# A change to a kernel

A Trainium2 kernel in raw Bass. Each change is traced through the code before it is run; then its result is given, and at the end why.

## The inputs

From the reference program:

~~~python
D_MODEL = 1024
BATCH = 1
SEQ = 1024
DEPTH = 1
DEC_BATCH = 8
DEC_SEQ = 4
PAST_LEN = 8192
PAGE_SIZE = 128
D_MIX = D_MODEL
D_ATTN = D_MIX // 2
D_CONV = D_MIX - D_ATTN
HEAD_DIM = 64
N_HEADS = D_ATTN // HEAD_DIM
N_KV_HEADS = 2
GROUP = N_HEADS // N_KV_HEADS
KV_DIM = N_KV_HEADS * HEAD_DIM
WINDOW = 128
ATTN_BLOCK = WINDOW
WIN_BUF = min(WINDOW, PAST_LEN)
CONV_W = 3
IN_SPLITS = (D_ATTN, D_ATTN + KV_DIM, D_ATTN + 2 * KV_DIM,
             D_ATTN + 2 * KV_DIM + D_CONV, D_ATTN + 2 * KV_DIM + 2 * D_CONV)
IN_COLS = D_ATTN + 2 * KV_DIM + 3 * D_CONV
N_ADA = 6
PEER_HEADS = 8
N_KEYS = 128
N_EXPERTS = N_KEYS * N_KEYS
PEER_TOPK = 16
D_KEY = 256
D_HALF = D_KEY // 2
PEER_BLOCK = 256
EPS = 1e-6
NEG_INF = -1e30
kernel_name = 'hymba_conv_swa_peer_step'
_drawn_inputs = setup_inputs
def setup_inputs(seed: int = 0) -> dict:
    key = jax.random.key(seed)
    ks = jax.random.split(key, 20)
    def nrm(k, shape, scale):
        return jax.random.normal(k, shape, jnp.float32) * scale
    return {
        'x_prompt': nrm(ks[0], (BATCH, SEQ, D_MODEL), 1.0),
        'x_sample': nrm(ks[1], (DEC_BATCH, DEC_SEQ, D_MODEL), 1.0),
        'c_prompt': nrm(ks[2], (BATCH, D_MODEL), 1.0),
        'c_sample': nrm(ks[3], (DEC_BATCH, D_MODEL), 1.0),
        'cache_k': nrm(ks[4], (DEPTH, DEC_BATCH, WIN_BUF, N_KV_HEADS, HEAD_DIM), 1.0),
        'cache_v': nrm(ks[5], (DEPTH, DEC_BATCH, WIN_BUF, N_KV_HEADS, HEAD_DIM), 1.0),
        'state_conv': nrm(ks[6], (DEPTH, DEC_BATCH, CONV_W - 1, D_CONV), 1.0),
        'norm_mix_g': 1.0 + nrm(ks[7], (DEPTH, D_MODEL), 0.05),
        'norm_ffn_g': 1.0 + nrm(ks[8], (DEPTH, D_MODEL), 0.05),
        'w_ada': nrm(ks[9], (DEPTH, D_MODEL, N_ADA * D_MODEL), 0.5 * D_MODEL ** -0.5),
        'b_ada': nrm(ks[10], (DEPTH, N_ADA * D_MODEL), 0.01),
        'w_in': nrm(ks[11], (DEPTH, D_MODEL, IN_COLS), D_MODEL ** -0.5),
        'conv_w': nrm(ks[12], (DEPTH, CONV_W, D_CONV), CONV_W ** -0.5),
        'attn_sinks': nrm(ks[13], (DEPTH, N_HEADS), 1.0),
        'w_out': nrm(ks[14], (DEPTH, D_MIX, D_MODEL), D_MIX ** -0.5),
        'peer_wq': nrm(ks[15], (DEPTH, D_MODEL, PEER_HEADS * D_KEY), D_MODEL ** -0.5),
        'peer_keys': nrm(ks[16], (DEPTH, PEER_HEADS, 2, N_KEYS, D_HALF), D_HALF ** -0.5),
        'peer_u': nrm(ks[17], (DEPTH, N_EXPERTS, D_MODEL), D_MODEL ** -0.5),
        'peer_v': nrm(ks[18], (DEPTH, N_EXPERTS, D_MODEL), 1.0),
        'norm_final_g': 1.0 + nrm(ks[19], (D_MODEL,), 0.05),
    }
def setup_inputs(seed=0):
    import zlib
    import numpy as np
    out = dict(_drawn_inputs(seed))
    spreads = {}
    factors = {'attn_sinks': 4.31}
    for name, (base, spread) in spreads.items():
        noise = np.random.default_rng([zlib.crc32(name.encode()), seed]).standard_normal(out[name].shape)
        drawn = base * np.exp(spread * noise) if base else spread * noise
        out[name] = jnp.asarray(drawn.astype(out[name].dtype))
    for name, factor in factors.items():
        out[name] = (out[name] * factor).astype(out[name].dtype)
    return out
~~~

## The kernel

This version passes the check below. Parts that the changes do not touch are left out, as marked.

~~~python
from contextlib import ExitStack
import numpy as np
import concourse.bass as bass
from concourse import mybir
D = 1024
KT = D // 128
SEQ, NS, TS = 1024, 8, 4
NSAMP = NS * TS
T = SEQ + NSAMP
PT = SEQ // 128
TT = PT + 1
AHEAD = 3
DH, NH, NKV = 64, 8, 2
GRP = NH // NKV
# ... lines 15 to 19 left out
PH, NK, TOPK = 8, 128, 16
# ... lines 21 to 42 left out
def rows_of(t):
    return 128 if t < PT else NSAMP
ORDER = [0, 1, 2, 3, 4, 5] + [base + c for c in range(CT) for base in (6, 10, 14)]
LATER = PT - AHEAD
FIRST = 8 * AHEAD
CA = AHEAD * 128
NA = CA + NSAMP
NB = LATER * 128
HALF = ((0, 384), (384, NB))
EARLY = list(range(AHEAD)) + [PT]
# ... lines 53 to 59 stand in the diff
    parts = [("T", AHEAD - 1)] + [("X", t) for t in range(AHEAD, PT)] + [("Q", h) for h in range(PH)] + [("W", q) for q in range(4)]
    parts += [("I", 2 * pos + half) for pos in range(len(ORDER)) for half in range(2)] + [("VN", 1)]
    for blk in range(AHEAD, PT):
        n = 2 * blk
        parts += [("S", n), ("P", n - 1), ("V", blk - 1), ("S", n + 1), ("P", n)] if blk > AHEAD else [
            ("S", n), ("KN", 1), ("S", n + 1), ("UT", 1), ("P", n)]
# ... lines 66 to 73 stand in the diff
def v_slot(m, k):
    r = v_row(m, k)
    return k % RING if r is None else r % VMORE
def v_free(m, k):
    r, batch = v_row(m, k), m * NV + k // VB
    if r is None:
        return max(batch - 1, 0)
# ... lines 81 to 86 stand in the diff
EV = [sum(kind != "H0" for kind, _ in PIECES[:i]) for i in range(len(PIECES) + 1)]
BESIDE_AT = {(6 + q // 2, q % 2): [i for i in range(len(BESIDE)) if i * 24 // len(BESIDE) == q] for q in range(24)}
WB = len(BESIDE) + len(AFTER)
# ... lines 90 to 109 left out
def build(nc, a, out):
    ctx = ExitStack()
    with ctx:
        def sb(name, shape, dt=f32):
            return ctx.enter_context(nc.sbuf_tensor(name, shape, dt))
        def sem(name):
# ... lines 116 to 122 stand in the diff
            n = int(np.prod(shape))
            v = arena[0:p, off:off + n]
            if len(shape) == 2:
                v = v.rearrange("p (a b) -> p a b", a=shape[0])
            if len(shape) == 3:
                v = v.rearrange("p (a b c) -> p a b c", a=shape[0], b=shape[1])
            return v
# ... lines 130 to 142 left out
        modrow, brow, grow = R(27296, 3, 512), R(28832, 3, 512), R(30368, 512)
# ... lines 144 to 154 left out
        S = [R(48288, GRP, 256), R(45216, GRP, 256)]
        PTb = [R(49312 + 1024 * i, 2, 512) for i in range(2)]
# ... lines 157 to 163 stand in the diff
        h2T2 = R(18688, KT, 128)
# ... lines 165 to 170 left out
        acc, vTB = R(49568, NB), R(50208, NB)
# ... lines 172 to 180 stand in the diff
        h2r = R(37024, KT, 128)
        Yp, x2b, g2v, gfv = (R(38048 + D * i, D) for i in range(4))
# ... lines 183 to 185 left out
        h2T = [R(43168 + D * i, KT, 128) for i in range(2)]
# ... lines 187 to 190 left out
        h2TS = sb("h2TS", [128, KT, NSAMP])
        ident, sel = sb("ident", [128, 128]), sb("sel", [128, NSAMP])
# ... lines 193 to 195 left out
        utail = sb("utail", [128, CT, 16])
        q16 = sb("q16", [128, NS, 16])
# ... lines 198 to 204 stand in the diff
        smx, sden = sb("smx", [16, NS]), sb("sden", [16, NS])
        ses = sb("ses", [16, NS])
# ... lines 207 to 223 left out
        sinkS = sb("sinkS", [16, NKV])
        PS = ctx.enter_context(nc.psum_tensor("PS", [128, 8, 512], f32))
# ... lines 226 to 243 stand in the diff
        wq_ld = [sem(f"wq_ld{i}") for i in range(4)]
        sc_ld = [sem(f"sc_ld{i}") for i in range(2)]
        u_ld = [sem(f"u_ld{i}") for i in range(UBUFS)]
        v_ld = [sem(f"v_ld{i}") for i in range(VSEMS)]
        last_ld = [sem(f"last_ld{i}") for i in range(5)]
# ... lines 249 to 252 left out
        def zrow(t):
            return zq[min(t, PT - 1)].rearrange("p a b -> p (a b)")
        def x1_rows(t):
            return x1_d[t * 128:t * 128 + rows_of(t), :]
# ... lines 257 to 271 left out
        def _(sp):
# ... lines 273 to 309 left out
            for kv in range(NKV):
                sp.dma_start(woutA[kv * 64:(kv + 1) * 64, 0:4, :],
                             a["w_out"][kv * 256:(kv + 1) * 256, :].rearrange("(i d) c -> d i c", d=64)).then_inc(s["wout_ld"], 16)
            sp.dma_start(woutA[:, 4:8, :], a["w_out"][512:1024, :].rearrange("(k p) c -> p k c", p=128)).then_inc(s["wout_ld"], 16)
            load_win(12)
            load_win(13)
# ... lines 316 to 323 stand in the diff
                load_win(pos)
            wqv = a["peer_wq"].rearrange("(k p) c -> p k c", p=128)
            sp.wait_ge(s["pe_p2"], len(ORDER))
            for i in range(2):
                sp.dma_start(keysN[i], a["peer_keys"].rearrange("h q n c -> n (h q) c")[:, i * PH:(i + 1) * PH, :]).then_inc(s["keys_ld"], 16)
            sp.wait_ge(s["piece_pe"], len(BESIDE))
            for h in range(3):
                sp.dma_start(wqA[h], wqv[:, :, h * 256:(h + 1) * 256]).then_inc(wqA_ld[h], 16)
            def load_scores(m):
                sp.wait_ge(s["idx_ready"], m - 1)
                if m >= 8:
# ... lines 335 to 352 stand in the diff
            sp.dma_start(sc_d[2:8, :, :].rearrange("m p c -> p m c"), stages).then_inc(s["sc_st"], 16)
            sp.wait_ge(s["sc_st"], 16)
            def load_winB(pos):
                sp.wait_ge(s["piece_pe"], AT[("Q", PH - 3) if pos == 0 else ("Q", PH - 1) if pos < 3 else ("I", 2 * pos - 5)] + 1)
# ... lines 357 to 360 left out
            def load_unit(m):
                load_scores(m)
# ... lines 363 to 370 stand in the diff
            sp.wait_ge(x1_st[0], 16)
# ... lines 372 to 376 left out
            sp.dma_start(g2v, mod_d[0, 5 * D:6 * D].partition_broadcast(128)).then_inc(s["vec6_ld"], 16)
            sp.dma_start(gfv, a["norm_final_g"].partition_broadcast(128)).then_inc(s["vec6_ld"], 16)
# ... lines 379 to 412 stand in the diff
        def _(po):
            po.wait_ge(s["ticked"], 1)
            for j in range(4):
                po.dma_start(brow[32 * j:32 * j + 9, :, :],
                             a["b_ada"].rearrange("(g j c) -> j g c", g=3, j=4)[j].partition_broadcast(9)).then_inc(s["row_ld"], 16)
# ... lines 418 to 479 left out
            def gather_v(m, b):
                if m == 0 and b == 0:
# ... lines 482 to 489 stand in the diff
                    po.indirect_dma_start(
# ... lines 491 to 493 left out
            def gather_last():
                po.wait_ge(s["pe_qn"], (TT - AHEAD) * PH)
# ... lines 496 to 513 left out
        def _(pe):
# ... lines 515 to 536 left out
            def piece(i):
                kind, n = PIECES[i]
                pe.wait_ge(s["piece_ev"], EV[i])
                if kind == "VN":
                    src, count = (vTB, LATER) if n else (vT, AHEAD)
# ... lines 542 to 547 left out
                if kind == "KN" and n == 0:
                    pe.transpose(PS[0:NSAMP, 6, 0:128], vT[:, CA:NA], ident[:, :])
                    pe.transpose(PS[0:NSAMP, 6, 128:256], kT[:, SEQ:T], ident[:, :])
# ... lines 551 to 556 stand in the diff
                        last = pe.transpose(PS[:, 6 + m // 4, (m % 4) * 128:(m % 4 + 1) * 128], cKn[:, m, :], ident[:, :])
                if kind == "S":
                    blk, p = n // 2, n % 2 * 64
                    lo = 128 if blk == 0 else 0
# ... lines 561 to 620 left out
                if kind == "I":
                    pos, half = n // 2, n % 2
                    lo, hi = HALF[half]
# ... lines 624 to 631 left out
                if kind in ("H0", "H1"):
# ... lines 633 to 637 left out
                    for k in range(KT):
# ... lines 639 to 645 stand in the diff
            for i in range(4):
# ... lines 647 to 651 left out
            pe.wait_ge(s["mod_ev"], 1)
# ... lines 653 to 743 left out
            pe.wait_ge(s["qA_ev"], PH)
            def queries(t, h):
                i, r = (t - AHEAD) * PH + h, rows_of(t)
                if i:
# ... lines 748 to 755 stand in the diff
                    for k in range(KT):
                        last = mm(PS[:, 6, half * r:(half + 1) * r], wq[:, k, c * 128:(c + 1) * 128], rhs[:, k, :], start=k == 0, stop=k == KT - 1)
                last.then_inc(s["pe_qn"], 1)
            def scores(m):
                t, c, u = m // 8, m // 2 % 4, m % 2
                pe.wait_ge(s["qn_ev"], (t - AHEAD) * PH + HU * u + HU)
                if m > FIRST:
                    pe.wait_ge(s["sn_ev"], m - FIRST)
                for j in range(HU):
                    h = HU * u + j
                    for half in range(2):
# ... lines 767 to 772 stand in the diff
                if q == 0 and m % 2 == 0 and m >= 2:
# ... lines 774 to 800 left out
            pe.wait_ge(s["h2T_ev"], 2)
            for n in range(UNITS + 2):
                t, h = (n + 9) // 8, (n + 9) % 8
                for q in range(NV):
                    for i in gap(n, q)[:1]:
                        piece(i)
                    if q == 1 and n % 2 == 1 and n >= 3:
# ... lines 808 to 813 stand in the diff
                        scores(n + 2)
                    if q == NV - 1 and n == FIRST - 1 or q == 1 and n >= FIRST and t < TT:
# ... lines 816 to 823 left out
        def _(ac):
# ... lines 825 to 873 left out
            def load_wqA(j):
                h = j % PH
                ac.dma_start(wqA[j % 3], wqv[:, :, h * 256:(h + 1) * 256]).then_inc(wqA_ld[j % 3], 16)
            def x1_load(t):
                ac.dma_start(x1B[t % 2][0:rows_of(t), :], x_rows(t)).then_inc(x4_ld[t % 2], 16)
            def x1_store(t, src):
                ac.dma_start(x1_rows(t), src).then_inc(x1_st[t % 2], 16)
            def exps_of(n):
                ac.wait_ge(s["m_done"], n + 1)
                par, lo = n % 2, 128 if n < 2 else 0
                for h in range(GRP):
# ... lines 885 to 906 stand in the diff
                    ac.wait_ge(s["piece_pe"], i + 1)
                    if kind == "VN":
# ... lines 909 to 911 left out
                    last.then_inc(s["piece_ev"], 1)
                    late_exps(i)
                    ac.wait_ge(s["piece_ev"], EV[i + 1])
                    dst, src = {"VN": (out["v_prompt"], vnat[:, PT - 1, :]), "KN": (out["k_prompt"], kn7), "UT": (out["conv_prompt"], utP)}[kind]
                    ac.dma_start(dst, src).then_inc(s["late_st"], 16)
# ... lines 917 to 921 left out
                        ac.dma_start(wout[:, 4:8, :], a["w_out"][512:1024, :].rearrange("(k p) c -> p k c", p=128)).then_inc(s["woutB_ld"], 16)
# ... lines 923 to 929 stand in the diff
                if kind == "S" and n < 2 * AHEAD:
                    exps_of(n)
# ... lines 932 to 937 stand in the diff
                if kind == "H1":
                    r = rows_of(n)
                    last = act_(zrow(n)[0:r, :], PS[0:r, 6:8, :].rearrange("p b c -> p (b c)"), ACT.Copy)
                if kind == "X":
                    if n == AHEAD:
                        ac.wait_ge(s["pe_h2T"], 2)
# ... lines 944 to 968 left out
                if kind == "I":
                    ct, (lo, hi) = ORDER[n // 2], HALF[n % 2]
                    src = PS[:, 6 + n % 2, 0:hi - lo]
                    if ct in (4, 5) or ct >= 10:
                        dst = kT[:, CA + lo:CA + hi] if ct == 4 else vTB[:, lo:hi] if ct == 5 else cgB[ct % 2][:, lo:hi]
# ... lines 974 to 976 left out
                    else:
                        k = ct if ct < 4 else ct - 2
# ... lines 979 to 1011 stand in the diff
# ... lines 1012 to 1021 left out
            def spread(g):
# ... lines 1023 to 1030 stand in the diff
                ac.wait_ge(s["x1_done"], t + 1)
                square_sum(h2A[1] if t == 1 else zq[t].rearrange("p a b -> p (a b)"), x1A[t], 128, t % 2, s["ss4_done"])
# ... lines 1033 to 1040 stand in the diff
            piece(AT["K", 0])
            piece(AT["K", 1])
            take_h2(0)
            ac.wait_ge(s["h2T_ev"], 1)
            spread(0)
            def exps(m):
                par = m % 2
# ... lines 1048 to 1055 left out
            def take_first_scores(m):
                ac.wait_ge(s["pe_sA"], m + 1)
                dst = scb[m] if m < 2 else stage[m - 2]
# ... lines 1059 to 1069 left out
            def take_queries(t, h):
                i, r = (t - AHEAD) * PH + h, rows_of(t)
                ac.wait_ge(s["pe_qn"], i + 1)
                act_(qT4[t % 2][:, 2 * h:2 * h + 2, 0:r], PS[:, 6, 0:2 * r].rearrange("p (a b) -> p a b", a=2), ACT.Copy).then_inc(s["qn_ev"], 1)
            def take_scores(m):
# ... lines 1075 to 1080 stand in the diff
            def selectors(m):
                par = m % 2
# ... lines 1083 to 1097 left out
            for n in range(UNITS + 2):
# ... lines 1099 to 1120 left out
                    act_(sqw[:, :], epsb[:, :], ACT.Sqrt)
# ... lines 1122 to 1132 stand in the diff
                    take_queries(t, h)
                if n + 1 < UNITS:
                    exps(n + 1)
                if n == UNITS + 1 or (n >= 9 and n % 8 == 1):
                    f = PT if n == UNITS + 1 else (n - 9) // 8
                    ac.wait_ge(s["y_sum"], f + 1)
                    r = rows_of(f)
# ... lines 1140 to 1146 stand in the diff
                ve.drain()
                ve.scalar_tensor_tensor(t, y0, y0, ms, ALU.mult, ALU.mult)
# ... lines 1149 to 1155 stand in the diff
            ve.memset(ss9[:, :], 1.0)
# ... lines 1157 to 1167 left out
            def all_rms(b):
                root, ms, y, t = (rin9[:, i, BATCH[b]] for i in range(4))
# ... lines 1170 to 1234 left out
            def sample_soft2(kv):
# ... lines 1236 to 1242 left out
                ve.tensor_tensor(SS, SS, sden[:, :].unsqueeze(2).to_broadcast([16, NS, 160]), ALU.mult).then_inc(s["sp_done"], 1)
            def residual(t, ps, x1, g1):
                ve.tensor_tensor(ps, ps, g1, ALU.mult)
                if t >= AHEAD:
# ... lines 1247 to 1259 stand in the diff
                if before == "S" and m < 2 * AHEAD:
                    soft2(m)
                if i >= 2 and PIECES[i - 2][0] == "S" and PIECES[i - 2][1] >= 2 * AHEAD:
# ... lines 1263 to 1273 stand in the diff
                if kind == "I" and ORDER[n // 2] < 14:
                    return
                if kind == "S" and n >= 2 * AHEAD or kind == "H1":
                    ve.wait_ge(s["piece_ev"], EV[i + 1])
                else:
                    ve.wait_ge(s["piece_pe"], i + 1)
                if kind == "VN":
                    lo, hi = (AHEAD, PT) if n else (0, AHEAD)
# ... lines 1282 to 1284 left out
                if kind == "I":
# ... lines 1286 to 1291 left out
                    ve.tensor_tensor(uB[:, c, 2 + lo:2 + hi], PS[:, 6 + n % 2, 0:hi - lo], cgB[c % 2][:, lo:hi], ALU.mult).then_inc(s["piece_ev"], 1)
# ... lines 1293 to 1295 left out
                if kind == "KN" and n == 0:
                    ve.tensor_copy(vnat[0:NSAMP, PT, :], PS[0:NSAMP, 6, 0:128])
                    ve.tensor_copy(kn8, PS[0:NSAMP, 6, 128:256])
# ... lines 1299 to 1304 stand in the diff
                    par, kv, lo = n % 2, n % 2, 128 if n < 2 else 0
                    if n == 2 * AHEAD:
                        ve.wait_ge(s["biasB_ld"], 16)
                    bias = biasP[:, kv * GRP:(kv + 1) * GRP, lo:256]
                    if n < 2 * AHEAD:
                        ps = PS[:, 6:8, :].rearrange("p b (i c) -> p (b i) c", i=2)
                        ve.scalar_tensor_tensor(S[par][:, :, lo:256], ps[:, :, lo:256], DH ** -0.5, bias, ALU.mult, ALU.add).then_inc(s["piece_ev"], 1)
# ... lines 1312 to 1337 left out
                    return
# ... lines 1339 to 1349 stand in the diff
                if step in (5, 9):
# ... lines 1351 to 1369 left out
            for c in range(CT):
                ve.tensor_copy(utail[:, c, :].rearrange("p (n t) -> p n t", n=NS), uS[:, c, :, TS:TS + 2])
# ... lines 1372 to 1387 stand in the diff
            hP = PS[:, 4:6, :].rearrange("p b c -> p (b c)")
            cf = cand.rearrange("p a b -> p (a b)")
            def top(m, piece):
                par, sc = m % 2, scb[m % 2]
# ... lines 1392 to 1460 left out
            def gated(f):
# ... lines 1462 to 1472 left out
                ve.sem_inc(s["y_sum"], 1)
# ... lines 1474 to 1480 stand in the diff
            for n in range(UNITS + 2):
                f = PT if n == UNITS + 1 else (n - 9) // 8 if n >= 9 and n % 8 == 1 else None
                after = {2: gap(n, 0), 3: gap(n, 1)[:1], 4: gap(n, 1)[1:], 5: gap(n, 2)[:1], 6: gap(n, 2)[1:], 0: gap(n - 1, 3)}
                if n < UNITS:
                    if n % 2 == 0:
                        ve.wait_ge(s["rep_done"], n // 2 + 1)
                    for b in range(NU):
# ... lines 1488 to 1492 left out
                        if n == 0 and b == 6:
# ... lines 1494 to 1499 stand in the diff
                        normed(f)
# ... lines 1501 to 1522 left out
    return {"ident": np.eye(128, dtype=np.float32), "sel": np.tile(np.eye(NSAMP, dtype=np.float32), (4, 1)),
            "iota": np.tile(np.arange(TOPK, dtype=np.float32), (128, 1)), "alibi_p": alibi_p,
            "alibi_s": alibi_s.reshape(16, NKV, NS * 160)}
# ... lines 1526 to 1551 left out
~~~

## The check

Each version is built for the chip and then run in the instruction-level simulator with its race detector on. The run must end, and the outputs must be finite and agree with the reference within bounds. A version can fail by a data race, a semaphore race, a deadlock, NaN or inf, wrong values, a read of memory that it has not written, or a refusal by the build. The simulator fills memory that was never written with NaN and refuses most reads of bytes that still belong to an earlier tile. The race detector takes semaphore waits and drains, with what follows from them, as order. Queue order serves between TensorE's matmuls and transposes, except in the row-tile case below; on another engine it does not order a compute instruction's write after an earlier compute instruction's read, whatever the distance. It also counts as data races, when nothing orders them, two engines on one PSUM bank and 32-partition quadrant, reads included; two matmuls from different row tiles of one tiling mode into one bank and quadrant; and two Pool instructions in which different Q7 cores both read or both write the same 16 partitions, the cores being counted from each operand's start partition. A wait on an engine's compute instruction covers its earlier compute instructions. Most reads of SBUF or PSUM bytes last written under another tensor's name are refused, padding included.

## Change 1, to the kernel above

~~~diff
--- before.py
+++ after.py
@@ -53,7 +53,7 @@
 NORMED = EARLY + list(range(AHEAD, PT))
 BATCH = (slice(0, len(EARLY)), slice(len(EARLY), TT))
 BESIDE = [("VN", 0), ("KN", 0), ("CK", 0), ("S", 0), ("S", 1), ("SA", 0), ("SB", 0), ("P", 0), ("P", 1), ("V", 0), ("S", 2), ("SC", 0),
-          ("S", 3), ("SD", 0), ("P", 2), ("SA", 1), ("SB", 1), ("P", 3), ("V", 1), ("S", 4), ("SC", 1), ("S", 5), ("SD", 1), ("P", 4),
+          ("S", 3), ("M2", 0), ("SD", 0), ("P", 2), ("SA", 1), ("SB", 1), ("P", 3), ("V", 1), ("S", 4), ("SC", 1), ("S", 5), ("SD", 1), ("P", 4),
           ("P", 5), ("V", 2)]
 AFTER = [("UT", 0), ("K", 0), ("K", 1), ("K", 2)]
 def woven():
@@ -66,8 +66,8 @@
     parts += [("P", 2 * PT - 1), ("V", PT - 1)]
     for t in range(AHEAD, TT):
         parts += [("H0", t), ("H1", t)]
-        if t > AHEAD:
-            parts.append(("T", t - 1))
+        if t == AHEAD + 1:
+            parts.append(("T", AHEAD))
     return parts + [("T", TT - 1)]
 def v_row(m, k):
     return m * TOPK + k - FIRST * TOPK if m >= FIRST else None
@@ -81,6 +81,9 @@
     if r < RING:
         return batch - 1
     return FIRST * NV + (r - VMORE) // VB + 1 if r >= VMORE else 0
+def h2_of(t):
+    return t + 1 if t <= AHEAD else AHEAD + 2
+LATE = range(AHEAD + 1, PT)
 WOVEN = woven()
 PIECES = BESIDE + AFTER + WOVEN
 AT = {piece: i for i, piece in enumerate(PIECES)}
@@ -116,7 +119,7 @@
             return ctx.enter_context(nc.semaphore(name))
         mod_d = nc.dram_tensor("mod_d", (1 + NS, NADA * D), f32, kind="Internal").ap()
         x1_d = nc.dram_tensor("x1_d", (T, D), f32, kind="Internal").ap()
-        h2T_d = nc.dram_tensor("h2T_d", (PT, 128, D), f32, kind="Internal").ap()
+        h2T_d = nc.dram_tensor("h2T_d", (128, D), f32, kind="Internal").ap()
         sc_d = nc.dram_tensor("sc_d", (FIRST, 128, 2 * NK), f32, kind="Internal").ap()
         arena = sb("arena", [128, 51360])
         def R(off, *shape, p=128):
@@ -157,7 +160,7 @@
         woutA = R(8192, KT, D)
         keysN = [R(0, PH, 128), R(36000, PH, 128)]
         x1A, h2A = [R(27296 + D * i, D) for i in range(AHEAD)], [R(30368 + D * (i % 2), D) for i in range(AHEAD)]
-        vecA = [R(32416 + D * i, D) for i in range(3)]
+        g1A = R(32416, D)
         keysT, keysE = R(16640, 2 * PH, 128), R(44192, PH, 128)
         wqA = [R(45216 + 2048 * i, KT, 256) for i in range(3)]
         qA0, qA12 = R(40096, 2 * PH, 128), R(19712, 2 * PH, 256)
@@ -172,9 +175,9 @@
         utP = R(50848, DC, p=2)
         uB = R(27296, CT, NB + 2)
         wout = R(27296, KT, D)
-        vecB = [R(45216 + D * i, D) for i in range(3)]
-        vecS = [R(18688 + D * i, D, p=NSAMP) for i in range(3)]
-        x1B, h2B, h2Tst = [R(49312, D), R(25088, D)], R(48288, D), [R(50336, KT, 128), R(26112, KT, 128)]
+        g1B = R(45216, D)
+        g1S = R(18688, D, p=NSAMP)
+        x1B, h2B = [R(49312, D), R(25088, D)], R(48288, D)
         wq = R(18688, KT, PH * 256)
         scb = [R(35488 + 256 * i, 2, NK) for i in range(2)]
         dsel = [R(36000 + 512 * i, TOPK, GT) for i in range(2)]
@@ -198,7 +201,8 @@
         carry = sb("carry", [128, CT, 2])
         cwn = sb("cwn", [3 * CT, 128])
         cT = sb("cT", [128, KT, 9])
-        modT = sb("modT", [128, 2, KT, 9])
+        modT, modT2 = sb("modT", [128, 2, KT, 9]), sb("modT2", [128, 2, KT, 9])
+        rin2 = sb("rin2", [128, TT])
         ss, rinv = sb("ss", [128, 3, 2]), sb("rinv", [128, 2])
         ss9, rin9 = sb("ss9", [128, TT]), sb("rin9", [128, 4, TT])
         mx, negm, esk, rs = (sb(n, [128, 2, 4]) for n in ("mx", "negm", "esk", "rs"))
@@ -226,18 +230,16 @@
         names = """const_ld table_ld row_ld state_ld cache_ld bias_ld biasS_ld mod_st pe_modT hT_sc cexp_done ct_ps ct_done
             pe_mod mod_ev ss9_done h_done pe_hT hT_ev pe_p2 p2_evA p2_evD conv_step conv_done z_convA z_conv
             piece_pe piece_ev m_done e_done p_done sm_done se_done sp_done ticked q16_done utail_done carried convB_done woutB_ld biasB_ld late_st
-            wout_ld vecA_ld x1A_ld vecB_ld vecS_ld keys_ld pe_o x1_done ss4_done h2_done pe_h2T h2T_ev
+            wout_ld g1A_ld x1A_ld g1B_ld g1S_ld keys_ld pe_o x1_done ss4_done h2_done pe_h2T h2T_ev
             pe_qA qA_ev pe_sA sA_ev sc_st vec6_ld x1_ld g2s_ld
             idx_ready exp_done dots_done gelu_done w_ready diag_ready pv_done y_ev y_sum fin_rd fin_ss
-            y_out x1B_done pe_cmb rep_done h2r_ev out_st g1_ld pe_qn qn_ev pe_sn sn_ev""".split()
+            y_out x1B_done root_done h2S_done x1T_ld h2R_done pe_late late_ev h2T_st h2T_ld pe_cmb rep_done h2r_ev out_st g1_ld pe_qn qn_ev pe_sn sn_ev""".split()
         s = {n: sem(n) for n in names}
         wada_ld = [sem(f"wada_ld{i}") for i in range(8)]
         x_ld = [sem(f"x_ld{i}") for i in range(2)]
         win_ld = [sem(f"win_ld{i}") for i in range(4)]
         x4_ld = [sem(f"x4_ld{i}") for i in range(2)]
         x1_st = [sem(f"x1_st{i}") for i in range(2)]
-        h2T_st = [sem(f"h2T_st{i}") for i in range(2)]
-        h2T_ld = [sem(f"h2T_ld{i}") for i in range(2)]
         wqA_ld = [sem(f"wqA_ld{i}") for i in range(3)]
         winB_ld = [sem(f"winB_ld{i}") for i in range(3)]
         sc2_st = [sem(f"sc2_st{i}") for i in range(2)]
@@ -316,8 +318,8 @@
             sp.wait_ge(s["piece_ev"], EV[AT["SB", 0] + 1])
             load_sample_bias(1)
             sp.wait_ge(s["mod_st"], 16 * 8)
-            for i, part in enumerate((2, 4, 3)):
-                sp.dma_start(vecA[i], mod_d[0, part * D:(part + 1) * D].partition_broadcast(128)).then_inc(s["vecA_ld"], 16)
+            sp.dma_start(g1A, mod_d[0, 2 * D:3 * D].partition_broadcast(128)).then_inc(s["g1A_ld"], 16)
+            sp.wait_ge(s["piece_pe"], AT["M2", 0] + 1)
             for t in range(AHEAD):
                 sp.dma_start(x1A[t], x_rows(t)).then_inc(s["x1A_ld"], 16)
             for pos in range(14, len(ORDER)):
@@ -335,18 +337,20 @@
                     q = (m - 8) // 4
                     sp.wait_ge(sc2_st[q % 2], 16 * (q // 2 + 1))
                 sp.dma_start(scb[m % 2], sc_d[m, :, :].rearrange("p (a b) -> p a b", a=2)).then_inc(sc_ld[m % 2], 16)
-            def load_h2T(t):
-                sp.wait_ge(s["h2r_ev"], 4 * (t - 1))
-                sp.wait_ge(h2T_st[t % 2], 16 * (t // 2))
-                sp.dma_start(h2T[t % 2], h2T_d[t, :, :].rearrange("p (k c) -> p k c", k=KT)).then_inc(h2T_ld[t % 2], 16)
+            def load_late(t):
+                sp.wait_ge(x1_st[t % 2], 16 * (t // 2 + 1 if t % 2 == 0 else (t + 1) // 2))
+                sp.dma_start(x2b, x1_rows(t)).then_inc(s["x1T_ld"], 16)
             def load_x1(t):
                 sp.dma_start(x2b[0:rows_of(t), :], x1_rows(t)).then_inc(s["x1_ld"], 16)
             def put_out(f):
                 sp.wait_ge(s["y_out"], f + 1)
                 dst = out["y_prompt"][f * 128:(f + 1) * 128, :] if f < PT else out["y_sample"]
                 sp.dma_start(dst, x2b[0:rows_of(f), :]).then_inc(s["out_st"], 16)
+                sp.wait_ge(s["out_st"], 16 * (f + 1))
+            def load_next(f):
                 if f + 1 < TT:
-                    sp.wait_ge(s["out_st"], 16 * (f + 1))
+                    if f + 2 > AHEAD and f + 2 in LATE:
+                        sp.wait_ge(s["pe_late"], 2 * (f + 2 - AHEAD))
                     sp.wait_ge(x1_st[(f + 1) % 2], 16 * ((f + 1) // 2 + 1))
                     load_x1(f + 1)
             sp.wait_ge(s["sA_ev"], 8)
@@ -363,8 +367,17 @@
                 for pos in (2 * m - 11, 2 * m - 10):
                     if 3 <= pos < len(ORDER):
                         load_winB(pos)
-            for m in range(2, 6):
-                load_scores(m)
+            def load_wqA(n):
+                sp.wait_ge(s["piece_pe"], AT["Q", n] + 1)
+                sp.dma_start(wqA[(PH + n) % 3], wqv[:, :, n * 256:(n + 1) * 256]).then_inc(wqA_ld[(PH + n) % 3], 16)
+            load_scores(2)
+            load_scores(3)
+            for n in range(3):
+                load_wqA(n)
+            load_scores(4)
+            for n in range(3, PH - 3):
+                load_wqA(n)
+            load_scores(5)
             for pos in range(3):
                 load_winB(pos)
             load_unit(6)
@@ -379,34 +392,36 @@
             for m in range(9, 13):
                 load_unit(m)
             sp.wait_ge(s["fin_ss"], 1)
-            load_h2T(2)
+            sp.wait_ge(s["h2r_ev"], 4)
+            sp.wait_ge(s["h2T_st"], 16)
+            sp.dma_start(h2T[0], h2T_d[:, :].rearrange("p (k c) -> p k c", k=KT)).then_inc(s["h2T_ld"], 16)
             put_out(0)
+            load_next(0)
             for m in range(13, 20):
                 load_unit(m)
             put_out(1)
             load_scores(20)
             load_scores(21)
+            load_late(AHEAD + 1)
             load_scores(22)
             sp.wait_ge(s["piece_ev"], EV[len(PIECES)])
-            sp.wait_ge(s["h2_done"], TT)
+            sp.wait_ge(s["h2_done"], h2_of(PT))
             for i in range(2):
                 sp.wait_ge(x1_st[i], 16 * (5 if i == 0 else 4))
-                sp.wait_ge(h2T_st[i], 16 * 3)
             for j in range(4):
                 sp.dma_start(wq[:, :, j * 512:(j + 1) * 512], wqv[:, :, j * 512:(j + 1) * 512]).then_inc(wq_ld[j], 16)
-            load_h2T(3)
             load_scores(FIRST - 1)
+            load_next(1)
             for f in range(2, TT):
-                if f + 2 < PT:
-                    load_h2T(f + 2)
                 put_out(f)
+                if f + AHEAD in LATE:
+                    load_late(f + AHEAD)
+                load_next(f)
                 if f == PT - 2:
                     sp.wait_ge(s["pe_sn"], UNITS - FIRST)
                     for j in range(TS):
                         sp.dma_start(g2s[j:NSAMP:TS, :], mod_d[1:9, 5 * D:6 * D]).then_inc(s["g2s_ld"], 16)
             sp.wait_ge(s["out_st"], 16 * TT)
-            for i in range(2):
-                sp.wait_ge(h2T_ld[i], 16 * 3)
             sp.wait_ge(s["g1_ld"], 16 * NG1)
             sp.wait_ge(s["late_st"], 16 * 3)
         @block.gpsimd
@@ -482,8 +497,7 @@
                     po.wait_ge(s["pe_o"], AHEAD)
                 if m == FIRST and b == 2:
                     po.wait_ge(x1_st[0], 16 * 5)
-                    po.wait_ge(h2T_st[0], 16 * 3)
-                    po.wait_ge(s["h2_done"], TT)
+                    po.wait_ge(s["h2_done"], h2_of(PT))
                 for k in range(b * VB, (b + 1) * VB):
                     if k % 2 == 0 and v_free(m, k):
                         po.wait_ge(s["pv_done"], v_free(m, k + 1))
@@ -551,6 +565,11 @@
                     pe.wait_ge(s["state_ld"], 16)
                     for c in range(CT):
                         last = pe.transpose(PS[:, 7, c * 16:(c + 1) * 16], stn[:, c * 128:(c + 1) * 128], ident[0:16, 0:16])
+                if kind == "M2":
+                    pe.wait_ge(s["mod_ev"], 3)
+                    for g in (1, 2):
+                        for c in range(4):
+                            last = pe.transpose(PS[:, 5 + g, c * 128:(c + 1) * 128], modrow[:, g, c * 128:(c + 1) * 128], ident[:, :])
                 if kind == "CK":
                     pe.wait_ge(s["cache_ld"], 32)
                     for m in range(NS):
@@ -639,7 +658,7 @@
                         last = mm(PS[0:r, 6 + half, :], zq[n][:, k, :], wout[:, k, half * 512:(half + 1) * 512], start=k == 0, stop=k == KT - 1)
                 if kind == "T":
                     r, h2 = rows_of(n), h2B if n >= AHEAD else h2A[n]
-                    pe.wait_ge(s["h2_done"], n + 1)
+                    pe.wait_ge(s["h2_done"], h2_of(n))
                     for k in range(KT):
                         last = pe.transpose(PS[:, 6 + k // 4, (k % 4) * r:(k % 4 + 1) * r], h2[0:r, k * 128:(k + 1) * 128], ident[0:r, 0:r])
                 last.then_inc(s["piece_pe"], 1)
@@ -748,8 +767,12 @@
                     pe.wait_ge(s["qn_ev"], i)
                 if t == AHEAD:
                     pe.wait_ge(wq_ld[h // 2], 16)
-                if h == 0 and t < PT:
-                    pe.wait_ge(h2T_ld[t % 2], 16 * (t // 2))
+                if h == 0 and t == AHEAD:
+                    pe.wait_ge(s["piece_ev"], EV[AT["T", AHEAD] + 1])
+                if h == 0 and t in LATE:
+                    pe.wait_ge(s["late_ev"], 2 * (t - AHEAD))
+                if h == 0 and t == PT:
+                    pe.wait_ge(s["h2S_done"], 1)
                 rhs = h2T[t % 2] if t < PT else h2TS
                 for half in range(2):
                     c = 2 * h + half
@@ -767,6 +790,14 @@
                         last = mm(PS[j * GT:(j + 1) * GT, 7, half * 128:(half + 1) * 128], qT4[t % 2][:, 2 * h + half, c * GT:(c + 1) * GT],
                                   keysT[:, 2 * h + half, :], start=True, stop=True)
                 last.then_inc(s["pe_sn"], 1)
+            def turn_late(t, part):
+                if part == 0:
+                    pe.wait_ge(s["h2R_done"], t - AHEAD)
+                pe.wait_ge(s["late_ev"], 2 * (t - AHEAD - 1) + part)
+                for j in range(4):
+                    k = 4 * part + j
+                    last = pe.transpose(PS[:, 6 + j // 2, (2 + j % 2) * 128:(3 + j % 2) * 128], x2b[:, k * 128:(k + 1) * 128], ident[:, :])
+                last.then_inc(s["pe_late"], 1)
             def weigh(m, q):
                 pe.wait_ge(s["diag_ready"], m + 1)
                 pe.wait_ge(v_ld[(m * NV + q) % VSEMS], 16 * VB * ((m * NV + q) // VSEMS + 1))
@@ -808,6 +839,8 @@
                         combine((n - 3) // 2)
                     for i in gap(n, q)[1:]:
                         piece(i)
+                    if q % 2 == 0 and (n + 10) % 8 == 0 and (n + 10) // 8 in LATE:
+                        turn_late((n + 10) // 8, q // 2)
                     if n in (FIRST - 2, FIRST - 1):
                         queries(AHEAD, HU * (n - FIRST + 2) + q)
                     if q == NV - 1 and FIRST <= n + 2 < UNITS:
@@ -885,22 +918,24 @@
                     act_(S[par][:, h, lo:256], S[par][:, h, lo:256], ACT.Exp, bias=negm[:, par, h:h + 1],
                          accum_out=rs[:, par, h:h + 1])
                 act_(esk[:, par, :], esk[:, par, :], ACT.Exp).then_inc(s["e_done"], 1)
+            def modulated(dst, src, k):
+                return act_(dst, src, ACT.Identity, scale=modT2[:, 1, k, 0:1], bias=modT2[:, 0, k, 0:1])
             def late_exps(i):
                 if i and PIECES[i - 1][0] == "S" and PIECES[i - 1][1] >= 2 * AHEAD:
                     exps_of(PIECES[i - 1][1])
             def late_squares(n):
                 r = rows_of(n)
                 ac.wait_ge(s["x1B_done"], n - AHEAD + 1)
+                ac.wait_ge(s["root_done"], n - 1)
                 square_sum(zrow(n), x1B[n % 2][0:r, :], r, n % 2, s["ss4_done"])
                 x1_store(n, x1B[n % 2][0:r, :])
                 if n > AHEAD and n + 1 < TT:
                     ac.wait_ge(x1_st[(n - 1) % 2], 16 * ((n - 1) // 2 + 1))
-                    ac.wait_ge(s["h2_done"], n)
+                    ac.wait_ge(s["h2_done"], AHEAD + 1)
                     x1_load(n + 1)
                 if n == 4:
-                    for v, part in enumerate((2, 4, 3)):
-                        for j in range(TS):
-                            ac.dma_start(vecS[v][j:NSAMP:TS, :], mod_d[1:9, part * D:(part + 1) * D]).then_inc(s["vecS_ld"], 16)
+                    for j in range(TS):
+                        ac.dma_start(g1S[j:NSAMP:TS, :], mod_d[1:9, 2 * D:3 * D]).then_inc(s["g1S_ld"], 16)
             def piece(i):
                 kind, n = PIECES[i]
                 if kind in ("VN", "KN", "UT") and n:
@@ -923,7 +958,7 @@
                     return
                 if kind == "H0" and n > AHEAD:
                     late_squares(n - 1)
-                if kind in ("VN", "KN", "CK", "UT", "H0", "SA"):
+                if kind in ("VN", "KN", "CK", "UT", "H0", "SA", "M2"):
                     return
                 if kind == "I" and ORDER[n // 2] >= 14:
                     return
@@ -932,6 +967,8 @@
                     return
                 if kind == "SB":
                     return
+                if kind == "T" and n == PT:
+                    late_squares(PT)
                 ac.wait_ge(s["piece_pe"], i + 1)
                 if kind == "S":
                     last = act_(S[n % 2], PS[:, 6:8, :].rearrange("p b (i c) -> p (b i) c", i=2), ACT.Copy, scale=DH ** -0.5)
@@ -979,33 +1016,28 @@
                         last = act_(zall[:, AHEAD + lo // 128:AHEAD + hi // 128, k, :], src.rearrange("p (t c) -> p t c", c=128), ACT.Copy)
                 if kind == "T":
                     r = rows_of(n)
-                    dst = h2T2 if n < AHEAD else h2Tst[n % 2] if n < PT else h2TS
-                    if AHEAD + 2 <= n < PT:
-                        ac.wait_ge(h2T_st[n % 2], 16 * (n // 2 - 1))
-                    act_(dst[:, 0:4, :], PS[:, 6, 0:4 * r].rearrange("p (k r) -> p k r", k=4), ACT.Copy)
-                    last = act_(dst[:, 4:8, :], PS[:, 7, 0:4 * r].rearrange("p (k r) -> p k r", k=4), ACT.Copy)
+                    if n == PT:
+                        act_(h2TS[:, 0:4, :], PS[:, 6, 0:4 * r].rearrange("p (k r) -> p k r", k=4), ACT.Copy)
+                        last = act_(h2TS[:, 4:8, :], PS[:, 7, 0:4 * r].rearrange("p (k r) -> p k r", k=4), ACT.Copy)
+                    else:
+                        for k in range(KT):
+                            last = modulated((h2T2 if n < AHEAD else h2T[n % 2])[:, k, :], PS[:, 6 + k // 4, (k % 4) * 128:(k % 4 + 1) * 128], k)
                 last.then_inc(s["piece_ev"], 1)
                 late_exps(i)
-                if kind == "T" and n == PT - 1:
-                    late_squares(PT)
                 if i and PIECES[i - 1][0] == "SB":
                     ac.wait_ge(s["sm_done"], PIECES[i - 1][1] + 1)
                     act_(SS, SS, ACT.Exp)
                     act_(ses[:, :], ses[:, :], ACT.Exp).then_inc(s["se_done"], 1)
-                if kind == "T" and n < PT:
+                if kind == "T" and n < AHEAD:
                     ac.wait_ge(s["piece_ev"], EV[i + 1])
-                    ac.dma_start(h2T_d[n, :, :].rearrange("p (k c) -> p k c", k=KT), dst).then_inc(h2T_st[n % 2], 16)
-                if kind == "Q":
-                    if n + 3 < PH:
-                        load_wqA(PH + n)
+                    ac.dma_start(h2T_d[:, :].rearrange("p (k c) -> p k c", k=KT), h2T2).then_inc(s["h2T_st"], 16)
                 if kind == "W":
                     ac.wait_ge(s["piece_ev"], EV[i + 1])
                     ac.dma_start(sc_d[8 + 4 * n:12 + 4 * n, :, :].rearrange("m p c -> p m c"), stage2[n % 2]).then_inc(sc2_st[n % 2], 16)
                 if kind == "I" and n == 2 * len(ORDER) - 3:
                     ac.dma_start(biasP, a["alibi_p"]).then_inc(s["biasB_ld"], 16)
                 if kind == "V" and n == PT - 1:
-                    for v, part in enumerate((2, 4, 3)):
-                        ac.dma_start(vecB[v], mod_d[0, part * D:(part + 1) * D].partition_broadcast(128)).then_inc(s["vecB_ld"], 16)
+                    ac.dma_start(g1B, mod_d[0, 2 * D:3 * D].partition_broadcast(128)).then_inc(s["g1B_ld"], 16)
                     x1_load(AHEAD)
                     x1_load(AHEAD + 1)
             for pos in range(len(ORDER)):
@@ -1023,8 +1055,14 @@
                 if g:
                     ac.wait_ge(s["rep_done"], g)
                 t, c = g // 4, g % 4
-                if 2 <= t < PT and c == 0:
-                    ac.wait_ge(h2T_ld[t % 2], 16 * (t // 2))
+                if t == 2 and c == 0:
+                    ac.wait_ge(s["h2T_ld"], 16)
+                if t == AHEAD and c == 0:
+                    ac.wait_ge(s["piece_ev"], EV[AT["T", AHEAD] + 1])
+                if t in LATE and c == 0:
+                    ac.wait_ge(s["late_ev"], 2 * (t - AHEAD))
+                if t == PT:
+                    ac.wait_ge(s["h2S_done"], 1)
                 src = h2T[t % 2][:, :, c * GT:(c + 1) * GT] if t < PT else h2TS[:, :, :]
                 act_(h2r.rearrange("p k (j i) -> p k j i", j=4), src.unsqueeze(2).to_broadcast([128, KT, 4, GT]), ACT.Copy).then_inc(s["h2r_ev"], 1)
             def first_squares(t):
@@ -1033,8 +1071,8 @@
                 x1_store(t, x1A[t])
             def take_h2(t):
                 ac.wait_ge(s["pe_h2T"], t + 1)
-                for half in range(2):
-                    last = act_(h2T[t][:, 4 * half:4 * half + 4, :], PS[:, 2 - 2 * t + half, :].rearrange("p (k r) -> p k r", k=4), ACT.Copy)
+                for k in range(KT):
+                    last = modulated(h2T[t][:, k, :], PS[:, 2 - 2 * t + k // 4, (k % 4) * 128:(k % 4 + 1) * 128], k)
                 last.then_inc(s["h2T_ev"], 1)
             act_(sqw[:, :], epsb[:, :], ACT.Sqrt)
             first_squares(0)
@@ -1075,6 +1113,12 @@
                 ac.wait_ge(s["pe_sn"], m - FIRST + 1)
                 ac.wait_ge(s["idx_ready"], m - 1)
                 act_(scb[m % 2], PS[:, 7, 0:256].rearrange("p (a b) -> p a b", a=2), ACT.Copy).then_inc(s["sn_ev"], 1)
+            def take_late(t, part):
+                ac.wait_ge(s["pe_late"], 2 * (t - AHEAD - 1) + part + 1)
+                for j in range(4):
+                    k = 4 * part + j
+                    last = modulated(h2T[t % 2][:, k, :], PS[:, 6 + j // 2, (2 + j % 2) * 128:(3 + j % 2) * 128], k)
+                last.then_inc(s["late_ev"], 1)
             def gelu(m):
                 ac.wait_ge(s["dots_done"], (m + 1) * NU)
                 act_(gel[:, m % 2, :], act[:, m % 2, :], ACT.Gelu).then_inc(s["gelu_done"], 1)
@@ -1122,11 +1166,16 @@
                 for q in range(NV - 1):
                     for i in gap(n, q):
                         piece(i)
+                late = (n + 10) // 8 if (n + 10) % 8 == 0 and (n + 10) // 8 in LATE else None
+                if late is not None:
+                    take_late(late, 0)
                 if n in (FIRST - 2, FIRST - 1):
                     for h2 in range(HU * (n - FIRST + 2), HU * (n - FIRST + 3)):
                         take_queries(AHEAD, h2)
                 if n >= FIRST and t < TT:
                     take_queries(t, h)
+                if late is not None:
+                    take_late(late, 1)
                 if FIRST <= n + 2 < UNITS:
                     take_scores(n + 2)
                 if n == FIRST - 1:
@@ -1140,7 +1189,7 @@
                     square_sum(fjunk[f] if f < 2 else PS[:, 2:4, :].rearrange("p b c -> p (b c)"), x2b[0:r, :], r, 2, s["fin_ss"])
         @block.vector
         def _(ve):
-            def inv_rms(par, r):
+            def inv_rms(par, r, dst):
                 ms, root, y0, t, y1 = (rin[0:r, i:i + 1] for i in range(5))
                 ve.tensor_scalar(ms, ss[0:r, par, 0:1], 1.0 / D, EPS, ALU.mult, ALU.add)
                 ve.reciprocal(y0, ss[0:r, par, 1:2])
@@ -1149,7 +1198,7 @@
                 ve.drain()
                 ve.tensor_scalar(t, t, -0.5, 1.5, ALU.mult, ALU.add)
                 ve.drain()
-                ve.tensor_tensor(rinv[0:r, 1:2], y0, t, ALU.mult)
+                ve.tensor_tensor(dst, y0, t, ALU.mult)
                 ve.drain()
             ve.memset(tickv[:, :], 0.0)
             ve.memset(epsb[:, :], EPS)
@@ -1247,13 +1296,16 @@
                     ve.wait_ge(x4_ld[t % 2], 16 * ((t - AHEAD) // 2 + 1))
                 ve.drain()
                 return ve.tensor_tensor(x1, x1, ps, ALU.add)
-            def norm2(t, h2, x1, scale, shift):
+            def root(t):
                 r = rows_of(t)
                 ve.wait_ge(s["ss4_done"], t + 1)
-                inv_rms(t % 2, r)
-                ve.scalar_tensor_tensor(h2, x1, rinv[0:r, 1:2], scale, ALU.mult, ALU.mult)
-                ve.drain()
-                ve.tensor_tensor(h2, h2, shift, ALU.add).then_inc(s["h2_done"], 1)
+                inv_rms(t % 2, r, rin2[0:r, t:t + 1])
+                ve.sem_inc(s["root_done"], 1)
+            def scale2(t, h2, x1):
+                ve.tensor_scalar(h2, x1, rin2[0:rows_of(t), t:t + 1], None, ALU.mult).then_inc(s["h2_done"], 1)
+            def scale_late(t):
+                ve.wait_ge(s["x1T_ld"], 16 * (t - AHEAD))
+                ve.tensor_scalar(x2b, x2b, rin2[:, t:t + 1], None, ALU.mult).then_inc(s["h2R_done"], 1)
             def piece(i):
                 kind, n = PIECES[i]
                 before, m = PIECES[i - 1] if i else (None, 0)
@@ -1263,11 +1315,22 @@
                     soft2(PIECES[i - 2][1])
                 if i >= 2 and PIECES[i - 2][0] == "SB":
                     sample_soft2(PIECES[i - 2][1])
-                if kind == "H0" and n > AHEAD or kind == "T" and n == PT - 1:
-                    m = n - 1 if kind == "H0" else PT
-                    r, v = rows_of(m), vecB if m < PT else vecS
-                    ve.wait_ge(s["piece_pe"], i if kind == "H0" else i + 1)
-                    norm2(m, h2B[0:r, :], x1B[m % 2][0:r, :], v[1][0:r, :], v[2][0:r, :])
+                if kind == "H0" and n > AHEAD:
+                    root(n - 1)
+                    if n - 1 == AHEAD:
+                        scale2(AHEAD, h2B, x1B[AHEAD % 2])
+                    return
+                if kind == "T" and n == PT:
+                    root(PT)
+                    ve.wait_ge(s["piece_pe"], AT["T", AHEAD] + 1)
+                    scale2(PT, h2B[0:NSAMP, :], x1B[PT % 2][0:NSAMP, :])
+                    ve.wait_ge(s["piece_ev"], EV[i + 1])
+                    for part, op in ((1, ALU.mult), (0, ALU.add)):
+                        last = ve.tensor_tensor(h2TS.rearrange("p k (n t) -> p k n t", n=NS), h2TS.rearrange("p k (n t) -> p k n t", n=NS),
+                                                modT2[:, part, :, 1:9].unsqueeze(3).to_broadcast([128, KT, NS, TS]), op)
+                        if part:
+                            ve.drain()
+                    last.then_inc(s["h2S_done"], 1)
                     return
                 if kind in ("P", "V", "SC", "SD", "K", "H0", "T", "Q", "W", "X") or kind in ("VN", "KN", "UT") and n:
                     return
@@ -1299,6 +1362,10 @@
                     for c in range(CT):
                         ve.tensor_copy(uS[:, c, :, 0:2], PS[:, 7, c * 16:(c + 1) * 16].rearrange("p (n t) -> p n t", n=NS))
                     last = ve.drain()
+                if kind == "M2":
+                    for g, lo in ((1, 2), (2, 0)):
+                        last = ve.tensor_copy(modT2[:, g - 1, :, :].rearrange("p (b c) n -> p b c n", b=2),
+                                              PS[:, 5 + g, :].rearrange("p (c j n) -> p j c n", c=4, j=4)[:, lo:lo + 2, :, 0:9])
                 if kind == "CK":
                     last = ve.tensor_copy(cKT, PS[:, 6:8, :].rearrange("p b (t c) -> p (b t) c", t=4))
                 if kind == "S":
@@ -1339,11 +1406,11 @@
                 if kind == "UT":
                     last = ve.tensor_copy(utP, PS[0:2, 6, :]) if n else ve.tensor_copy(utS, PS[0:16, 7, :])
                 if kind == "H1":
-                    r, v = rows_of(n), vecB if n < PT else vecS
-                    ve.wait_ge(s["vecB_ld"], 48)
+                    r, g1 = rows_of(n), g1B if n < PT else g1S
+                    ve.wait_ge(s["g1B_ld"], 16)
                     if n == PT:
-                        ve.wait_ge(s["vecS_ld"], 16 * 3 * TS)
-                    residual(n, zrow(n)[0:r, :], x1B[n % 2][0:r, :], v[0][0:r, :]).then_inc(s["x1B_done"], 1)
+                        ve.wait_ge(s["g1S_ld"], 16 * TS)
+                    residual(n, zrow(n)[0:r, :], x1B[n % 2][0:r, :], g1[0:r, :]).then_inc(s["x1B_done"], 1)
                     return
                 last.then_inc(s["piece_ev"], 1)
             for step in range(len(ORDER)):
@@ -1372,16 +1439,17 @@
             ve.tensor_copy(carry[:, :, :], uP[:, :, CA:CA + 2])
             ve.drain().then_inc(s["utail_done"], 1)
             ve.sem_inc(s["carried"], 1)
-            ve.wait_ge(s["vecA_ld"], 48)
+            ve.wait_ge(s["g1A_ld"], 16)
             ve.wait_ge(s["x1A_ld"], 16 * AHEAD)
             def first_residual(t):
                 ve.wait_ge(s["pe_o"], t + 1)
                 bank = 2 - 2 * (t % 2)
-                residual(t, PS[:, bank:bank + 2, :].rearrange("p b c -> p (b c)"), x1A[t], vecA[0]).then_inc(s["x1_done"], 1)
+                residual(t, PS[:, bank:bank + 2, :].rearrange("p b c -> p (b c)"), x1A[t], g1A).then_inc(s["x1_done"], 1)
             def first_norm(t):
                 if t == 2:
                     ve.wait_ge(s["pe_h2T"], 1)
-                norm2(t, h2A[t], x1A[t], vecA[1], vecA[2])
+                root(t)
+                scale2(t, h2A[t], x1A[t])
             piece(AT["UT", 0])
             first_residual(0)
             first_norm(0)
@@ -1474,7 +1542,7 @@
             def normed(f):
                 r = rows_of(f)
                 ve.wait_ge(s["fin_ss"], f + 1)
-                inv_rms(2, r)
+                inv_rms(2, r, rinv[0:r, 1:2])
                 ve.scalar_tensor_tensor(x2b[0:r, :], x2b[0:r, :], rinv[0:r, 1:2], gfv[0:r, :], ALU.mult, ALU.mult).then_inc(s["y_out"], 1)
             for part in range(6):
                 top(0, part)
@@ -1494,6 +1562,8 @@
                             first_norm(1)
                         for i in after.get(b, ()):
                             piece(i)
+                        if b == 6 and (n + 11) % 8 == 0 and (n + 11) // 8 in LATE:
+                            scale_late((n + 11) // 8)
                         if f is not None and b == 5:
                             gated(f)
                     if f is not None:
~~~

### Trace

1. Hunks in order.
- BESIDE gains ("M2", 0) after ("S", 3). Woven keeps only T AHEAD and T PT. h2_of and LATE = 4..7 are new.
- h2T_d shrinks to one tile. vecA, vecB and vecS become g1A, g1B and g1S, and h2Tst goes.
- modT2 and rin2 are added, and the semaphore list changes.
- SP: x1A loads wait for M2. load_h2T is replaced by one h2T[0] load plus load_late into x2b. put_out is split from load_next, and the wqA loads of the Q pieces move here.
- Pool: one wait is dropped and one changed.
- PE: M2 transposes into banks 6 and 7, turn_late writes columns 256..511 of both, and waits change.
- ACT: modulated copies, take_late, late_squares moved, new spread waits.
- DVE: root, scale2, scale_late, M2 copy, h2TS modulation.

2. M2 layout. `brow` is cut "(g j c)" with g=3, j=4, c=512, so a mod column is 2048g + 512j + c. Part 3 is g=1, j=2,3, and part 4 is g=2, j=0,1. The copy loop `((1, 2), (2, 0))` puts part 3 in modT2[:,0] and part 4 in modT2[:,1]. The view "(c j n)" gives n=32 and keeps 0:9. The destination k = 4b + c stands for column 512b + 128c + p, which matches. `modulated` scales by index 1 and biases by index 0, as norm2 did with parts 4 and 3. Whether all 128 rows of modrow are written for g=1,2 lies in left-out lines.

3. M2 timing. BESIDE now has 27 entries and M2 is index 13. 13*24//27 = 11, which is position (11, 1). SP waits for it before load_win(14), so position 11 needs nothing behind that wait. modrow is 27296..28831 and x1A[0] starts at 27296; `sp.wait_ge(s["piece_pe"], AT["M2", 0] + 1)` orders the overwrite. DVE increments piece_ev for M2 and ACT returns early, so EV stays one per piece. soft2(3) now runs at the head of M2, still before P 2.

4. h2_done. Increments are tiles 0, 1, 2, then 3 at H0 of 4, then PT: five. h2_of gives 1, 2, 3, 4 and 5 for PT. The SP and Pool waits use 5. Counts agree.

5. root and the late squares. DVE H0 n runs root(n-1), waiting ss4_done >= n; ACT raises it in late_squares(n-1), at its own H0 n, after x1B_done from H1 n-1. For PT, ACT runs late_squares(8) before waiting for T 8, and root(8) needs ss4_done 9. No cycle appears.
Does x1_load(n+1) overwrite x1B[(n-1)%2] while ACT still squares tile n-1? Take n=5, tile 6 into slot 0, held by tile 4. late_squares(5) waits x1B_done 3, which DVE raises after root(4), and root(4) waited ss4_done 5. The store wait covers the DMA read. Tile 3's DVE read is covered by h2_done 4.

6. h2TS. ACT fills it in T 8. DVE waits `piece_ev` EV[i+1], multiplies, drains, adds and raises h2S_done. Both readers, queries(PT) and spread of t=8, wait on it. The broadcast shapes are [128, 8, 8, 4] on both sides. This is ordered.

7. g1S at 18688 overlays h2T2, which a DMA stores to h2T_d. SP waits h2T_st 16 before loading h2T[0], and ACT's spread at g=8 waits h2T_ld 16. Exactly where H0 5 falls against that spread depends on the left-out gap().

8. x2b. It is now shared by the final rows (load_x1) and the late tiles (load_late, scale_late, turn_late). The uses by unit:
- scale_late: `(n + 11) % 8 == 0`, so n=21 tile 4, n=29 tile 5, n=37 tile 6, n=45 tile 7.
- turn_late: `(n + 10) % 8 == 0`, so n=22, 30, 38, 46.
- finals: f=1 at n=17, f=2 at n=25, f=3 at n=33.

So x2b must go: out 1, late 4, final 2, out 2, late 5, final 3. Each load_next after a load_late must wait for that tile's transposes.

9. SP by hand, first trip. put_out(1) waits out_st 32, then load_late(4) waits x1_st[0] 48 and starts a DMA into x2b. Then come load_scores(22), the wait for all pieces, h2_done 5, x1_st 80 and 64, the wq loads, load_scores(23) (idx_ready 22) and load_next(1). In load_next(1) the guard is `if f + 2 > AHEAD and f + 2 in LATE`. With f=1, f+2 = 3, and 3 > 3 is false, so there is no pe_late wait. The other wait, x1_st[0] >= 32, is already met. load_x1(2) then writes x2b.

10. Can another wait on that path supply the order? SP never waits on x1T_ld. The idx_ready, piece_ev and sc2_st values tell of top results, pieces and score stores. None of these is raised because scale_late(4) or turn_late(4) finished: turn_late(4) is in unit 22, and its part 1 follows queries that need the wq just being loaded. Part of the left-out top() raises idx_ready, but 22 there counts tiles 0 to 21, before tile 4's unit 22 transposes on PE. The load into x2b thus meets PE reads, and possibly the DVE in-place write, with nothing between.

11. Middle trip, to see whether step 9 is only an edge case. For f=2: put_out(2), then load_late(5) starts a DMA into x2b. load_next(2) has f+2 = 4, waits pe_late >= 2*(4-3) = 2, the count for tile 4, met since unit 22, and x1_st[1] >= 32, also met. load_x1(3) then writes x2b directly behind load_late(5). Tile 5's transposes would be pe_late 4. The Trainium skill's DMA page ("Two DMAs through the same engine are not ordered") says one queue does not order two DMAs, only the completion semaphore does, so even the two writes race. f=3 waits 4 where tile 6 needs 6. f=4 waits 6 where tile 7 needs 8. At f=5, f+2 = 7 asks for 8, one trip late. The guard is one tile behind `load_late(f + AHEAD)` throughout.

12. Remaining places. turn_late part 0 at n=30 writes banks 6 and 7 while take_scores(31) reads bank 7 on ACT. Its printed waits are h2R_done and late_ev; whether neighbouring left-out waits cover sn_ev stays open. T 3 writes h2T[1] after tile 1's spreads if gap() places it beyond unit 14, which the piece count (about 96, T 3 near the end) supports. The wq load over x1B[1] and g1S is covered by piece_ev, h2_done 5 and x1_st.

13. Weighing. The pe_late guard leaves load_x1(2) unordered against tile 4's use of x2b, and load_x1(3) unordered against load_late(5) on every schedule. Wrong values would follow too, but the race detector meets the unordered pair at the access. The possible bank 7 conflict is also a race. The forecast is a data race on x2b.

Verdict before the run: it fails with a data race (chance of passing: 4 in 100).

### Result

The version failed with a data race.

~~~text
RaceCondition: Single-core race (core 0)
WRITE(arena) without proper synchronization with prior op WRITE(arena) that updates x1T_ld to 16, but this WRITE only waited on x1T_ld >= 0. Both are SDMA packets (numbered per (queue, engine) ring, over the whole run, in the order their producers registered them): prior is packets on HWDGE queue of SP (qSPDynamicHW) engines 0,1,2,3,4,5,6,7,8,9,10,11,12,13,14,15 (#125 on engine 0); current is packets on HWDGE queue of SP (qSPDynamicHW) engines 0,1,2,3,4,5,6,7,8,9,10,11,12,13,14,15 (#132 on engine 0): same ring (engine 0), but no packet from #125 up to (not including) #132 carries DMB or WB, an [cut]
Prior Instruction I-284 :  SP DMACopy wait:S[x1_st0]>=48 out=[dt.float32@arena_set+39072:[[51360, 128], [1, 1024]]] in=[dt.float32@x1_d_set+524288:[[1024, 128], [1, 1024]]] queue=qSPDynamicHW mode=Copy oob_is_err=True cce_op=AluOpType.bypass single_packet=False ant_dge_precooked=True  update:S[x1T_ld]+=16
Current Instruction I-300 :  SP DMACopy wait:S[x1_st0]>=32 out=[dt.float32@arena_set+39072:[[51360, 128], [1, 1024]]] in=[dt.float32@x1_d_set+262144:[[1024, 128], [1, 1024]]] queue=qSPDynamicHW mode=Copy oob_is_err=True cce_op=AluOpType.bypass single_packet=False ant_dge_precooked=True  update:S[x1_ld]+=16
~~~

## Trying a fix

Steps 9 and 10 found it: I-284 is `load_late(4)`, I-300 `load_x1(2)`, both writing x2b. The guard needs pe_late `2 * f`. Also, `turn_late`, `queries` and `scores` share banks 6 and 7 with ACT copies, lacking sn_ev, qn_ev and late_ev waits; those are added.

~~~diff
--- before.py
+++ after.py
@@ -350,6 +350,6 @@
             def load_next(f):
                 if f + 1 < TT:
-                    if f + 2 > AHEAD and f + 2 in LATE:
-                        sp.wait_ge(s["pe_late"], 2 * (f + 2 - AHEAD))
+                    if f + AHEAD in LATE:
+                        sp.wait_ge(s["pe_late"], 2 * f)
                     sp.wait_ge(x1_st[(f + 1) % 2], 16 * ((f + 1) // 2 + 1))
                     load_x1(f + 1)
@@ -768,4 +768,6 @@
                 if t == AHEAD:
                     pe.wait_ge(wq_ld[h // 2], 16)
+                if h == (0 if t == AHEAD else PH - 1) and t + 1 in LATE:
+                    pe.wait_ge(s["late_ev"], 2 * (t - AHEAD) + 1)
                 if h == 0 and t == AHEAD:
                     pe.wait_ge(s["piece_ev"], EV[AT["T", AHEAD] + 1])
@@ -783,4 +785,6 @@
                 t, c, u = m // 8, m // 2 % 4, m % 2
                 pe.wait_ge(s["qn_ev"], (t - AHEAD) * PH + HU * u + HU)
+                if m % 8 == 0 and t + 1 in LATE:
+                    pe.wait_ge(s["late_ev"], 2 * (t + 1 - AHEAD))
                 if m > FIRST:
                     pe.wait_ge(s["sn_ev"], m - FIRST)
@@ -794,4 +798,8 @@
                 if part == 0:
                     pe.wait_ge(s["h2R_done"], t - AHEAD)
+                    pe.wait_ge(s["piece_ev"], EV[len(PIECES)])
+                    pe.wait_ge(s["sn_ev"], PH * (t - AHEAD - 1))
+                else:
+                    pe.wait_ge(s["qn_ev"], 2 if t == AHEAD + 1 else PH * (t - AHEAD))
                 pe.wait_ge(s["late_ev"], 2 * (t - AHEAD - 1) + part)
                 for j in range(4):
~~~

For f = 1 to 4 `load_next(f)` now waits pe_late 2, 4, 6, 8, the count after tile f + AHEAD, so each x2b load follows the transposes. The bank waits follow ACT's order: late part 0, queries, late part 1, scores; at unit 22 only queries 0 and 1 precede part 1 on PE. The main risks are a deadlock through left-out ACT lines and an unordered reuse of h2T. A pass is more likely than not. Chance of passing: 72 in 100.

The patched version passed the check.

The run confirms that x2b is ordered, without deadlock; the patched version was not run on a chip. The guard line cures the reported fault. The PSUM waits went in together and none was tested alone. `turn_late` already had a late_ev wait, `queries` had a qn_ev wait, and `scores` had qn_ev and sn_ev waits. The piece_ev wait guards against a late piece in the left-out gap() and may be surplus.

## Why change 1 failed

The deciding rule is that a shared queue or ring does not by itself order two writes of DMAs; the first one must be known complete, as by a wait for its completion semaphore or for something that follows from it. The Trainium skill's DMA page says the same. Before the change `x2b` held final rows only, and `put_out` waited for `out_st` before the next load. The late tiles are a second user, whose last reader is `turn_late`; its `pe_late` count implies h2R_done and x1T_ld.

A chip is exposed as well, because for f=2 `load_x1(3)` is issued right behind `load_late(5)`, and tile rows can be replaced before the transposes read them (not run).

The trace in hindsight. Steps 9 and 11 decided it: the skipped guard at f=1 and the one-tile lag afterwards.

Step 1 is false in "Woven keeps only T AHEAD and T PT": `parts = [("T", AHEAD - 1)]` still puts T 2 at its head. Nothing in the forecast rests on this. Step 10 is false in "counts tiles 0 to 21": idx_ready counts units, and there are only nine tiles. Its conclusion about idx_ready also rested on the left-out body of `top`; the message settles that nothing there ordered the two DMAs.

Steps 2, 7 and 12 left doubts resting on omitted lines. The failing run stopped before it could settle the bank 7 doubt of step 12. The patched version adds an sn_ev wait at that place, so its pass does not tell whether left-out waits already covered it. Step 12 looked at bank 7 only: `queries` also writes bank 6, where `take_late` reads, and its printed waits did not count late_ev part 0. The modrow rows and h2T2 timing drew no complaint in the patched version.

To carry over. When a buffer gains a second user between existing loads, write out the load sequence trip by trip and check that each overwriting DMA waits for the last reader of the tile loaded just before it, the first guarded trip included.
